# Final layer-norm phase rewritten: unrolled tiles, statistics summed on the scalar engine, eight input buffers, stores issued from the sync queue

A Trainium2 kernel in raw Bass, reviewed for correctness before it was run.

## The reference

~~~python
import jax, jax.numpy as jnp
from jax import lax
import numpy as np
D_MODEL = 1024
BATCH = 1
SEQ = 2048
DEPTH = 1
DEC_BATCH = 1
DEC_SEQ = 512
PAST_LEN = 128
MIX_WIDTH = D_MODEL
RET_WIDTH = MIX_WIDTH // 2
RET_HEADS = 4
RET_DK = RET_WIDTH // RET_HEADS
RET_DV = RET_WIDTH // RET_HEADS
RET_CHUNK = 128
MLA_HEADS = 8
MLA_D_NOPE = 64
MLA_D_ROPE = 32
MLA_D_V = (MIX_WIDTH - RET_WIDTH) // MLA_HEADS
MLA_Q_LORA = D_MODEL // 4
MLA_KV_LORA = D_MODEL // 8
MLA_BLOCK_Q = 128
N_EXPERTS = 16
EXPERT_FF = D_MODEL
EC_CAPACITY_FACTOR = 2
ROPE_BASE = 10000.0
LN_EPS = 1e-5
RMS_EPS = 1e-6
DN_ALPHA = (2.0 * DEPTH) ** 0.25
DN_BETA = (8.0 * DEPTH) ** -0.25
IN_COLS = 4 * RET_WIDTH + MLA_Q_LORA + MLA_KV_LORA + MLA_D_ROPE
kernel_name = "hymba_retnet_mla_ec_moe_encoder"
def layer_norm(x, w, b):
    xf = x.astype(jnp.float32)
    mu = jnp.mean(xf, axis=-1, keepdims=True)
    var = jnp.mean(jnp.square(xf - mu), axis=-1, keepdims=True)
    return ((xf - mu) * lax.rsqrt(var + LN_EPS) * w.astype(jnp.float32) + b.astype(jnp.float32)).astype(x.dtype)
def rms_norm(x, w):
    xf = x.astype(jnp.float32)
    ms = jnp.mean(jnp.square(xf), axis=-1, keepdims=True)
    return (xf * lax.rsqrt(ms + RMS_EPS) * w.astype(jnp.float32)).astype(x.dtype)
def rope(x):
    S, d = x.shape[1], x.shape[-1]
    inv = 1.0 / (ROPE_BASE ** (jnp.arange(0, d, 2, dtype=jnp.float32) / d))
    ang = jnp.arange(S, dtype=jnp.float32)[:, None] * inv[None, :]
    shape = (S,) + (1,) * (x.ndim - 3) + (d // 2,)
    cos = jnp.cos(ang).reshape(shape)
    sin = jnp.sin(ang).reshape(shape)
    xf = x.astype(jnp.float32)
    x1, x2 = xf[..., : d // 2], xf[..., d // 2:]
    return jnp.concatenate([x1 * cos - x2 * sin, x2 * cos + x1 * sin], axis=-1).astype(x.dtype)
def retention_one_direction(q, k, v, log_gamma, strict):
    B, H, S, dk = q.shape
    dv = v.shape[-1]
    C = RET_CHUNK
    n = S // C
    qc = q.reshape(B, H, n, C, dk)
    kc = k.reshape(B, H, n, C, dk)
    vc = v.reshape(B, H, n, C, dv)
    pos = jnp.arange(C, dtype=jnp.float32)
    diff = pos[:, None] - pos[None, :]
    mask = (diff > 0) if strict else (diff >= 0)
    decay = jnp.where(mask[None], jnp.exp(log_gamma[:, None, None] * jnp.maximum(diff, 0.0)[None]), 0.0)
    scores = jnp.einsum('bhncd,bhnmd->bhncm', qc, kc) * decay[None, :, None]
    o_intra = jnp.einsum('bhncm,bhnme->bhnce', scores, vc)
    k_w = jnp.exp(log_gamma[:, None] * (C - 1 - pos)[None, :])
    kv = jnp.einsum('bhncd,bhnce->nbhde', kc * k_w[None, :, None, :, None], vc)
    chunk_decay = jnp.exp(log_gamma * C)[None, :, None, None]
    def step(state, kv_c):
        return chunk_decay * state + kv_c, state
    _, prev = lax.scan(step, jnp.zeros((B, H, dk, dv), q.dtype), kv)
    q_w = jnp.exp(log_gamma[:, None] * (pos + 1.0)[None, :])
    o_cross = jnp.einsum('bhncd,nbhde->bhnce', qc * q_w[None, :, None, :, None], prev)
    return (o_intra + o_cross).reshape(B, H, S, dv)
def bidirectional_retention(q, k, v, log_gamma_fwd, log_gamma_bwd):
    fwd = retention_one_direction(q, k, v, log_gamma_fwd, False)
    flip = lambda t: jnp.flip(t, axis=2)
    bwd = flip(retention_one_direction(flip(q), flip(k), flip(v), log_gamma_bwd, True))
    return fwd + bwd
def mla_attention(q_nope, q_rope, k_nope, k_rope, v):
    B, S, H, _ = q_nope.shape
    nb = S // MLA_BLOCK_Q
    scale = (MLA_D_NOPE + MLA_D_ROPE) ** -0.5
    def to_blocks(t):
        return jnp.moveaxis(t.reshape((B, nb, MLA_BLOCK_Q) + t.shape[2:]), 1, 0)
    def block(args):
        qn, qr = args
        s = (jnp.einsum('bqhd,bkhd->bhqk', qn, k_nope)
             + jnp.einsum('bqhd,bkd->bhqk', qr, k_rope)).astype(jnp.float32) * scale
        p = jax.nn.softmax(s, axis=-1).astype(v.dtype)
        return jnp.einsum('bhqk,bkhd->bqhd', p, v)
    out = lax.map(block, (to_blocks(q_nope), to_blocks(q_rope)))
    return jnp.moveaxis(out, 0, 1).reshape(B, S, H * MLA_D_V)
def token_mixer(x, w_in, ret_decay_fwd, ret_decay_bwd, ret_gn_w, mla_q_norm_w, mla_w_uq,
                mla_kv_norm_w, mla_w_ukv, mla_out_norm_w, w_out):
    B, S, _ = x.shape
    proj = x @ w_in
    sizes = [RET_WIDTH, RET_WIDTH, RET_WIDTH, RET_WIDTH, MLA_Q_LORA, MLA_KV_LORA, MLA_D_ROPE]
    offsets = np.cumsum(sizes)[:-1].tolist()
    rq, rk, rv, rg, cq, ckv, kr = jnp.split(proj, offsets, axis=-1)
    rq = rope(rq.reshape(B, S, RET_HEADS, RET_DK))
    rk = rope(rk.reshape(B, S, RET_HEADS, RET_DK)) * (RET_DK ** -0.5)
    rv = rv.reshape(B, S, RET_HEADS, RET_DV)
    to_bhsd = lambda t: jnp.transpose(t, (0, 2, 1, 3)).astype(jnp.float32)
    o = bidirectional_retention(to_bhsd(rq), to_bhsd(rk), to_bhsd(rv),
                                jax.nn.log_sigmoid(ret_decay_fwd.astype(jnp.float32)),
                                jax.nn.log_sigmoid(ret_decay_bwd.astype(jnp.float32)))
    o = jnp.transpose(o, (0, 2, 1, 3))
    mu = jnp.mean(o, axis=-1, keepdims=True)
    var = jnp.mean(jnp.square(o - mu), axis=-1, keepdims=True)
    o = ((o - mu) * lax.rsqrt(var + LN_EPS)).reshape(B, S, RET_WIDTH) * ret_gn_w.astype(jnp.float32)
    ret_out = jax.nn.silu(rg) * o.astype(x.dtype)
    q = (rms_norm(cq, mla_q_norm_w) @ mla_w_uq).reshape(B, S, MLA_HEADS, MLA_D_NOPE + MLA_D_ROPE)
    q_nope, q_rope = q[..., :MLA_D_NOPE], rope(q[..., MLA_D_NOPE:])
    kv = (rms_norm(ckv, mla_kv_norm_w) @ mla_w_ukv).reshape(B, S, MLA_HEADS, MLA_D_NOPE + MLA_D_V)
    k_nope, v = kv[..., :MLA_D_NOPE], kv[..., MLA_D_NOPE:]
    k_rope = rope(kr)
    mla_out = rms_norm(mla_attention(q_nope, q_rope, k_nope, k_rope, v), mla_out_norm_w)
    return jnp.concatenate([ret_out, mla_out], axis=-1) @ w_out
def expert_choice_moe(x2d, w_router, w_gate, w_up, w_down):
    n, D = x2d.shape
    cap = EC_CAPACITY_FACTOR * n // N_EXPERTS
    affinity = jax.nn.softmax((x2d @ w_router).astype(jnp.float32), axis=-1)
    gates, idx = lax.top_k(affinity.T, cap)
    xe = x2d[idx]
    h = jax.nn.silu(jnp.einsum('ecd,edf->ecf', xe, w_gate)) * jnp.einsum('ecd,edf->ecf', xe, w_up)
    ye = jnp.einsum('ecf,efd->ecd', h, w_down) * gates[..., None].astype(x2d.dtype)
    return jnp.zeros_like(x2d).at[idx.reshape(-1)].add(ye.reshape(-1, D))
def encoder_layer(x, w_in, ret_decay_fwd, ret_decay_bwd, ret_gn_w, mla_q_norm_w, mla_w_uq,
                  mla_kv_norm_w, mla_w_ukv, mla_out_norm_w, w_out, ln1_w, ln1_b,
                  w_router, w_gate, w_up, w_down, ln2_w, ln2_b):
    mix = token_mixer(x, w_in, ret_decay_fwd, ret_decay_bwd, ret_gn_w, mla_q_norm_w, mla_w_uq,
                      mla_kv_norm_w, mla_w_ukv, mla_out_norm_w, w_out)
    x = layer_norm(DN_ALPHA * x + mix, ln1_w, ln1_b)
    B, S, D = x.shape
    moe = expert_choice_moe(x.reshape(B * S, D), w_router, w_gate, w_up, w_down).reshape(B, S, D)
    return layer_norm(DN_ALPHA * x + moe, ln2_w, ln2_b)
def setup_inputs(seed: int = 0) -> dict:
    key = jax.random.key(seed)
    ks = jax.random.split(key, 24)
    f32 = jnp.float32
    nrm = lambda k, shape, scale: jax.random.normal(k, shape, f32) * scale
    decay_base = jnp.asarray(np.log(2.0 ** (5 + np.arange(RET_HEADS)) - 1.0), f32)
    return {
        "x_prompt": nrm(ks[0], (BATCH, SEQ, D_MODEL), 1.0),
        "x_sample": nrm(ks[1], (DEC_BATCH, DEC_SEQ, D_MODEL), 1.0),
        "w_in": nrm(ks[2], (DEPTH, D_MODEL, IN_COLS), D_MODEL ** -0.5),
        "ret_decay_fwd": decay_base[None] + nrm(ks[3], (DEPTH, RET_HEADS), 0.1),
        "ret_decay_bwd": decay_base[None] + nrm(ks[4], (DEPTH, RET_HEADS), 0.1),
        "ret_gn_w": 1.0 + nrm(ks[5], (DEPTH, RET_WIDTH), 0.01),
        "mla_q_norm_w": 1.0 + nrm(ks[6], (DEPTH, MLA_Q_LORA), 0.01),
        "mla_w_uq": nrm(ks[7], (DEPTH, MLA_Q_LORA, MLA_HEADS * (MLA_D_NOPE + MLA_D_ROPE)), MLA_Q_LORA ** -0.5),
        "mla_kv_norm_w": 1.0 + nrm(ks[8], (DEPTH, MLA_KV_LORA), 0.01),
        "mla_w_ukv": nrm(ks[9], (DEPTH, MLA_KV_LORA, MLA_HEADS * (MLA_D_NOPE + MLA_D_V)), MLA_KV_LORA ** -0.5),
        "mla_out_norm_w": 1.0 + nrm(ks[10], (DEPTH, MLA_HEADS * MLA_D_V), 0.01),
        "w_out": nrm(ks[11], (DEPTH, MIX_WIDTH, D_MODEL), MIX_WIDTH ** -0.5 * DN_BETA),
        "ln1_w": 1.0 + nrm(ks[12], (DEPTH, D_MODEL), 0.01),
        "ln1_b": nrm(ks[13], (DEPTH, D_MODEL), 0.01),
        "w_router": nrm(ks[14], (DEPTH, D_MODEL, N_EXPERTS), D_MODEL ** -0.5),
        "w_gate": nrm(ks[15], (DEPTH, N_EXPERTS, D_MODEL, EXPERT_FF), D_MODEL ** -0.5),
        "w_up": nrm(ks[16], (DEPTH, N_EXPERTS, D_MODEL, EXPERT_FF), D_MODEL ** -0.5),
        "w_down": nrm(ks[17], (DEPTH, N_EXPERTS, EXPERT_FF, D_MODEL), EXPERT_FF ** -0.5 * DN_BETA),
        "ln2_w": 1.0 + nrm(ks[18], (DEPTH, D_MODEL), 0.01),
        "ln2_b": nrm(ks[19], (DEPTH, D_MODEL), 0.01),
    }
def reference(x_prompt, x_sample, w_in, ret_decay_fwd, ret_decay_bwd, ret_gn_w, mla_q_norm_w, mla_w_uq,
              mla_kv_norm_w, mla_w_ukv, mla_out_norm_w, w_out, ln1_w, ln1_b, w_router, w_gate, w_up,
              w_down, ln2_w, ln2_b):
    y_prompt = x_prompt
    y_sample = x_sample
    for l in range(DEPTH):
        layer_params = (w_in[l], ret_decay_fwd[l], ret_decay_bwd[l], ret_gn_w[l], mla_q_norm_w[l], mla_w_uq[l],
                        mla_kv_norm_w[l], mla_w_ukv[l], mla_out_norm_w[l], w_out[l], ln1_w[l], ln1_b[l],
                        w_router[l], w_gate[l], w_up[l], w_down[l], ln2_w[l], ln2_b[l])
        y_prompt = encoder_layer(y_prompt, *layer_params)
        y_sample = encoder_layer(y_sample, *layer_params)
    return (y_prompt, y_sample)
_drawn_inputs = setup_inputs
def setup_inputs(seed=0):
    import zlib
    import numpy as np
    out = dict(_drawn_inputs(seed))
    spreads = {}
    factors = {'ret_gn_w': 8.0,
     'mla_q_norm_w': 8.0,
     'mla_kv_norm_w': 7.296,
     'mla_out_norm_w': 8.0,
     'ln1_w': 4.835,
     'ln1_b': 5.082,
     'ln2_w': 5.783,
     'ln2_b': 5.681}
    for name, (base, spread) in spreads.items():
        noise = np.random.default_rng([zlib.crc32(name.encode()), seed]).standard_normal(out[name].shape)
        drawn = base * np.exp(spread * noise) if base else spread * noise
        out[name] = __import__('jax').numpy.asarray(drawn.astype(out[name].dtype))
    for name, factor in factors.items():
        out[name] = (out[name] * factor).astype(out[name].dtype)
    return out
~~~

## The kernel before

This version passed the check below.

Parts that the change does not touch are left out, as marked.

~~~python
from contextlib import ExitStack
import concourse.bass as bass
from concourse import mybir
F32 = mybir.dt.float32
F32R = mybir.dt.float32r
BF16 = mybir.dt.bfloat16
I32 = mybir.dt.int32
ALU = mybir.AluOpType
ACT = mybir.ActivationFunctionType
AX = mybir.AxisListType.X
P = 128
D = 1024
DK = D // P
SEQ_P, SEQ_S = 2048, 512
T = SEQ_P + SEQ_S
NT = T // P
NTP = SEQ_P // P
RH, RD = 4, 128
RW = RH * RD
QL, KVL, KR = 256, 128, 32
LAT = QL + KVL + KR
MH, MN, MV = 8, 64, 64
E, FF = 16, 1024
CAP_P, CAP_S = 2 * SEQ_P // E, 2 * SEQ_S // E
ALPHA = 2.0 ** 0.25
LN_EPS, RMS_EPS = 1e-5, 1e-6
RSCALE = float(RD) ** -0.5
MSCALE = float(MN + KR) ** -0.5
C_ID, C_TRI, C_D1, C_D2 = 0, 128, 256, 384
C_POS = 512
C_KEEP = C_POS + 4
C_IOTA = C_KEEP + 2 * NT
C_TOK = C_IOTA + CAP_P
C_W = C_TOK + 2 * NT
# ... lines 35 to 46 left out
class Core:
# ... lines 48 to 51 left out
    def sem(self, name):
        self.counted.append(self.nc.alloc_semaphore(name))
# ... lines 54 to 58 left out
def setup_phase(c, ctx):
    nc, d = c.nc, c.d
    c.const = ctx.enter_context(nc.sbuf_tensor("const", [P, C_W], F32))
    c.ident = c.const[:, C_ID:C_ID + P]
    c.psum = ctx.enter_context(nc.psum_tensor("psum", [P, 8, 512], F32))
    c.decayT = ctx.enter_context(nc.sbuf_tensor("decayT", [P, RH, P], F32))
    c.kw = ctx.enter_context(nc.sbuf_tensor("kw", [P, RH, 2], F32))
    c.qw = ctx.enter_context(nc.sbuf_tensor("qw", [P, 2, RH], F32))
    c.cd = ctx.enter_context(nc.sbuf_tensor("cd", [P, 2, RH], F32))
    c.lg = ctx.enter_context(nc.sbuf_tensor("lg", [P, 2, RH], F32))
    const_in, ln_steps, exps, tables = (c.sem(n) for n in ("const_in", "ln_steps", "exp_steps", "tables"))
    with ExitStack() as ph:
        sb = lambda n, s, dt=F32: ph.enter_context(nc.sbuf_tensor(n, s, dt))
# ... lines 72 to 126 left out
def split_weights(c, ph, name, src, hi, lo, width, n_stage=2):
    stage = [ph.enter_context(c.nc.sbuf_tensor(f"{name}_stage{b}", [P, width], F32)) for b in range(n_stage)]
# ... lines 129 to 145 left out
def retention_forward_phase(c):
    nc, d = c.nc, c.d
    W = 3 * RW
    with ExitStack() as ph:
        sb = lambda n, s, dt=F32: ph.enter_context(nc.sbuf_tensor(n, s, dt))
# ... lines 151 to 175 left out
        B_Q, B_K, B_V = 2, 3, 4
# ... lines 177 to 190 left out
        with nc.Block() as block:
# ... lines 192 to 284 left out
            def _(a):
# ... lines 286 to 290 left out
                def slot(t, b):
                    before, now, after = edge(t)
                    o = 1 - b
                    if before:
# ... lines 295 to 297 left out
                        a.activation(rec[o][:, 0, :, :], ps[:, 5, :].rearrange("p (h e) -> p h e", h=RH), ACT.Copy
                                     ).then_inc(s["qT_copied"], 1)
                        a.activation(flat(kT[:]), ps[:, 6, :], ACT.Copy).then_inc(s["kT_copied"], 1)
                        a.wait_ge(s["kv_made"], t)
                        a.activation(flat(rec[o][:, 1, :, :]), ps[:, 6, :], ACT.Copy).then_inc(s["kvb_copied"], 1)
                    if after:
                        take_x_hi(t + 1, o)
                    if now:
                        a.wait_ge(s["v_projected"], t + 1)
                        a.activation(flat(v_[b][:]), ps[:, B_V, :], ACT.Copy).then_inc(s["v_copied"], 1)
                take_x_hi(0, 0)
                per_tile(a, slot)
            @block.vector
            def _(v):
# ... lines 312 to 334 left out
                def slot(t, b):
# ... lines 336 to 361 left out
                    if before:
# ... lines 363 to 368 left out
                        v.tensor_tensor(rec[o][:, 2, :, :], ps[:, 7, :].rearrange("p (h e) -> p h e", h=RH),
                                        weighted[:], ALU.add).then_inc(s["o_made"], 1)
                take_x_lo(0, 0)
                per_tile(v, slot)
def retention_backward_phase(c, latents):
# ... lines 374 to 376 left out
    with ExitStack() as ph:
        sb = lambda n, s, dt=F32: ph.enter_context(nc.sbuf_tensor(n, s, dt))
# ... lines 379 to 407 left out
        tile = lambda u: u * -1 + (NT - 1)
        def per_tile(eng, body):
            body(0, 0)
            body(1, 1)
# ... lines 412 to 421 left out
        with nc.Block() as block:
            @block.sync
            def _(sp):
                def load(u, b):
                    sp.dma_start(x[b][:], rows[tile(u)]).then_inc(x_in[b], 16)
                    sp.dma_start(rt[b][:].rearrange("p a n -> p (a n)"), rope_rows[tile(u)]).then_inc(x_in[b], 16)
                    sp.dma_start(rec[b][:].rearrange("p a h e -> p (a h e)"), d["rec"][tile(u)]
                                 ).then_inc(rec_in[b], 16)
# ... lines 430 to 433 left out
                def slot(u, b):
                    before, now, after = edge(u)
                    if not isinstance(u, int) or 0 < u < NT - 1:
                        sp.wait_ge(s["x_turned"], u)
                        sp.wait_ge(s["kr_rotated"], u)
                        sp.wait_ge(s["state_made"], u)
                        sp.wait_ge(s["o_made"], u)
                        load(u + 1, 1 - b)
                    if now:
                        sp.wait_ge(s["ret_made"], u + 1)
                        sp.dma_start(d["ret"][tile(u)], flat(ret[b][:])).then_inc(ret_out[b], 16)
                per_tile(sp, slot)
                for b in range(2):
                    sp.wait_ge(ret_out[b], 16 * (NT // 2))
            @block.tensor
            def _(pe):
                def turn(u, b, arrived):
                    pe.wait_ge(x_in[b], arrived)
                    wait_from_one(pe, s["x_hi_made"], u)
                    wait_from_one(pe, s["x_lo_made"], u)
# ... lines 454 to 497 left out
            def _(a):
                w_make_hi(a)
                def take_x_hi(u, b):
                    a.wait_ge(s["x_turned"], u + 1)
                    a.activation(x_hi[b][:].rearrange("p k n -> p (k n)"),
                                 ps[:, 0:2, :].rearrange("p a n -> p (a n)"), ACT.Copy).then_inc(s["x_hi_made"], 1)
                def slot(u, b):
                    before, now, after = edge(u)
# ... lines 506 to 522 left out
                    if now:
                        a.wait_ge(s["lat_projected"], u + 1)
                        wait_from_one(a, s["var_made"], u)
                        a.activation(junk[:, 0:QL], ps[:, 3, 0:QL], ACT.Square, accum_out=sq[:, 0:1])
                        a.activation(junk[:, QL:QL + KVL], ps[:, 3, QL:QL + KVL], ACT.Square, accum_out=sq[:, 1:2]
                                     ).then_inc(s["squared"], 1)
                        a.wait_ge(s["var_made"], u + 1)
                        wait_from_one(a, s["rstd_made"], u)
                        a.activation(root[:], var[:], ACT.Sqrt).then_inc(s["rooted"], 1)
                take_x_hi(0, 0)
                per_tile(a, slot)
            @block.vector
            def _(v):
# ... lines 536 to 545 left out
                def slot(u, b):
                    before, now, after = edge(u)
                    if now:
                        v.wait_ge(s["crossed"], u + 1)
                        wait_from_one(v, s["o_made"], u)
                        v.tensor_tensor(weighted[:], ps[:, 4, :].rearrange("p (h e) -> p h e", h=RH),
                                        bc(c.qw[:, 1, :], 2, [P, RH, RD]), ALU.mult).then_inc(s["cross_weighted"], 1)
# ... lines 553 to 557 left out
                        v.wait_ge(s["cross_weighted"], u + 1)
                        wait_from_one(v, s["normed"], u)
                        v.tensor_tensor(o[:], rec[b][:, 2, :, :], weighted[:], ALU.add).then_inc(s["o_made"], 1)
                        v.wait_ge(s["state_decayed"], u + 1)
                        v.scalar_tensor_tensor(out=state[1 - b][:], in0=rec[b][:, 1, :, :], scalar=keep,
                                               in1=decayed[:], op0=ALU.mult, op1=ALU.add).then_inc(s["state_made"], 1)
                        v.wait_ge(s["o_made"], u + 1)
                        for h in range(RH):
                            ins = v.bn_stats(bstat[:, h, :], o[:, h, :])
                        ins.then_inc(s["stats"], 1)
                        wait_apart(v, s["stats"], u + 1, s["v_passed"])
                        for h in range(RH):
                            ins = v.bn_aggr(mv[:, h, :], bstat[:, h, :])
                        ins.then_inc(s["aggregated"], 1)
                    if before:
                        v.wait_ge(s["lat_hi_made"], u)
# ... lines 574 to 584 left out
                    if now:
                        v.wait_ge(s["squared"], u + 1)
                        v.wait_ge(s["aggregated"], u + 1)
                        v.tensor_scalar(var[:, 0:RH], mv[:, :, 1], LN_EPS, None, ALU.add)
                        v.tensor_scalar(var[:, RH:RH + 1], sq[:, 0:1], 1.0 / QL, RMS_EPS, ALU.mult, ALU.add)
                        v.tensor_scalar(var[:, RH + 1:RH + 2], sq[:, 1:2], 1.0 / KVL, RMS_EPS, ALU.mult, ALU.add
                                        ).then_inc(s["var_made"], 1)
                        v.wait_ge(s["rooted"], u + 1)
                        v.reciprocal(rstd[:], root[:]).then_inc(s["rstd_made"], 1)
                        v.wait_ge(s["rstd_made"], u + 1)
                        for h in range(RH):
                            ins = v.tensor_scalar(o[:, h, :], o[:, h, :], mv[:, h, 0:1], rstd[:, h:h + 1],
                                                  ALU.subtract, ALU.mult)
                        ins.then_inc(s["normed"], 1)
                        if not isinstance(u, int) or u >= 2:
                            v.wait_ge(s["lat_turned"], u - 1)
# ... lines 601 to 610 left out
                        ins.then_inc(s["kr_turning"], 1)
                        v.wait_ge(s["normed"], u + 1)
                        if not isinstance(u, int) or u >= 2:
                            v.wait_ge(ret_out[b], u * 8 - (0 if b == 0 else 8))
# ... lines 615 to 620 left out
NB = T // 512
SLOTS = 4 * 8 + 2
UNITS = 4 * 8 + 2
BLOCK_OF = [j // 8 for j in range(SLOTS)]
PREP_MISC = 2 * NB + 3 + 1
# ... lines 626 to 654 left out
def attention_phase(c, latents):
# ... lines 656 to 658 left out
    KQ = MN + KR
    with ExitStack() as ph:
        sb = lambda n, s, dt=F32: ph.enter_context(nc.sbuf_tensor(n, s, dt))
# ... lines 662 to 682 left out
        MISC = sum(map(len, misc)) + 1
        ropeT = krT
        def heads(eng, head):
            with eng.Fori(0, MH // 2 - 1) as i:
                head(i * 2, 0, True)
# ... lines 688 to 708 left out
        with nc.Block() as block:
            @block.sync
            def _(sp):
                def load_weights(h):
                    sp.dma_start(wq_raw[:], d["w_uq"][h]).then_inc(s["w_in"], 16)
                    sp.dma_start(wkv_raw[:], d["w_ukv"].rearrange("p (h n) -> h p n", h=MH)[h]).then_inc(s["w_in"], 16)
                load_weights(0)
                sp.wait_ge(s["w_lo_made"], 1)
# ... lines 717 to 830 left out
            def _(a):
                def take(what, b, k, n, h, bank=7):
                    a.wait_ge(s["bank7_filled"], n + 1)
                    if what in ("K", "Q"):
                        cols = slice(512 * k, 512 * (k + 1))
                        dst = (kT if what == "K" else qT)[b][0]
                        a.activation(dst[0:MN, cols], ps[0:MN, bank, :], ACT.Copy).then_inc(s["bank7_hi_taken"], 1)
                    elif what == "V":
                        ts = slice(8 * k, min(8 * k + 8, NT))
                        src = ps[:, bank, 0:(ts.stop - ts.start) * MV].rearrange("p (t e) -> p t e", e=MV)
                        a.activation(vals[b][0][:, ts, 0:MV], src, ACT.Copy).then_inc(s["bank7_hi_taken"], 1)
                    elif what == "row":
                        a.activation(qT[b][0][KQ:KQ + 1, 512 * k:512 * (k + 1)], ps[0:1, 7, :], ACT.Copy, scale=-1.0
                                     ).then_inc(s["bank7_taken"], 1)
                def split_weights_hi(h, prev_v):
                    a.wait_ge(s["w_in"], h * 32 + 32)
                    wait_from_one(a, s["bank7_filled"], prev_v)
                    a.activation(wq[0][:], wq_raw[:], ACT.Copy)
                    a.activation(wkv[0][:], wkv_raw[:], ACT.Copy).then_inc(s["w_hi_made"], 1)
                def exponentials(j, g):
                    a.wait_ge(s["scored"], g + 1)
# ... lines 852 to 854 left out
                    wait_from_one(a, s["lo_made"], g)
                    a.activation(p_raw[:], src, ACT.Exp, scale=MSCALE).then_inc(s["raw_made"], 1)
                for b in range(2):
                    a.activation(kT[b][0][MN:KQ, :], krT[MN:KQ, :], ACT.Copy).then_inc(s["krT_hi_made"], 1)
                split_weights_hi(0, 0)
                for n, (what, k) in enumerate(first_items):
# ... lines 861 to 863 left out
                def head(h, hb, more):
                    if more:
                        split_weights_hi(h + 1, h * MISC + (PREP_MISC - 1))
                    for j, us, ms in slots(h, more):
# ... lines 868 to 874 left out
                        if j in (7, 15, 23, 31, 33):
# ... lines 876 to 879 left out
                            else:
                                wait_from_one(a, s["bank7_filled"], misc_number(h - 1, "out", 4) + 1)
                            a.activation(oT[:], ps[0:MV + 1, 4, :], ACT.Copy).then_inc(s["oT_made"], 1)
                heads(a, head)
            @block.vector
            def _(v):
                def take(what, b, k, n, h, n_hi, hb, bank=7):
# ... lines 887 to 918 left out
                    else:
                        v.wait_ge(s["bank7_filled"], n + 1)
                        src = ps[:, 7, 0:4 * (MV + 1)].rearrange("p (q e) -> p q e", e=MV + 1)
                        v.reciprocal(den[:], src[:, :, MV]).then_inc(s["den_made"], 1)
                        v.wait_ge(s["den_made"], h * NB + (k + 1))
                        ob = (hb + k) % 2
# ... lines 925 to 995 left out
def output_phase(c, aff):
    nc, d, ps = c.nc, c.d, c.psum
    with ExitStack() as ph:
        sb = lambda n, s, dt=F32: ph.enter_context(nc.sbuf_tensor(n, s, dt))
# ... lines 1000 to 1026 left out
        acc_rows = d["acc"].rearrange("(t p) n -> t p n", p=P)
        def per_tile(eng, body):
            body(0, 0)
            body(1, 1)
# ... lines 1031 to 1037 left out
        with nc.Block() as block:
            @block.sync
            def _(sp):
# ... lines 1041 to 1043 left out
                def load_x(u, b):
                    sp.dma_start(x[b][:], rows[u]).then_inc(x_in[b], 16)
                for b in range(2):
                    load_cat(b, b)
                    load_x(b, b)
                sp.dma_start(fw[:], d["feature_w"]).then_inc(s["const_in"], 16)
                sp.dma_start(router[:], d["w_router"].rearrange("(k p) e -> p k e", p=P)).then_inc(s["const_in"], 16)
                sp.dma_start(ln_w[:], d["ln1_w"].partition_broadcast(P)).then_inc(s["const_in"], 16)
                sp.dma_start(ln_b[:], d["ln1_b"].partition_broadcast(P)).then_inc(s["const_in"], 16)
                load_w(sp)
                def slot(u, b):
# ... lines 1055 to 1069 left out
            def _(pe):
                def turn(u, b):
                    pe.wait_ge(s["scaled"], u + 1)
                    wait_from_one(pe, s["weighted"], u)
                    for k in range(DK):
                        ins = pe.transpose(ps[:, k // 4, (k % 4) * P:(k % 4 + 1) * P], cat[b][:, k * P:(k + 1) * P],
# ... lines 1076 to 1107 left out
                pe.wait_ge(w_ready, DK)
                pe.wait_ge(s["const_in"], 64)
                per_tile(pe, slot)
            @block.scalar
            def _(a):
                w_make_hi(a)
                def scale(u, b, arrived):
                    a.wait_ge(cat_in[b], arrived)
                    a.activation(junk[:], cat[b][:, RW:D], ACT.Square, accum_out=sq[:]).then_inc(s["squared"], 1)
                    a.wait_ge(s["ms_made"], u + 1)
                    a.activation(mroot[:], ms[:], ACT.Sqrt).then_inc(s["rooted"], 1)
                    a.wait_ge(s["mrstd_made"], u + 1)
                    a.activation(cat[b][:, RW:D], cat[b][:, RW:D], ACT.Copy, scale=mrstd[:]).then_inc(s["scaled"], 1)
                def make_hi(u, b):
                    a.wait_ge(s["weighted"], u + 1)
                    a.activation(cat_hi[b][:], weighted[:], ACT.Copy).then_inc(s["hi_made"], 1)
                def slot(u, b):
                    if there(u, -2):
# ... lines 1126 to 1132 left out
                    if there(u, -1):
                        a.wait_ge(s["var_made"], u)
                        a.activation(root[:], var[:], ACT.Sqrt).then_inc(s["ln_rooted"], 1)
                    if there(u, 1):
                        make_hi(u + 1, 1 - b)
                    if there(u, -1):
                        a.wait_ge(s["x1_made"], u)
                        if not isinstance(u, int) or u >= 3:
                            a.wait_ge(stored[1 - b], (u - 1) * 16 - (0 if b == 1 else 16))
                        a.activation(x1a[1 - b][:], x1[1 - b][:], ACT.Copy, scale=ALPHA).then_inc(s["alpha_made"], 1)
                scale(0, 0, 32)
                make_hi(0, 0)
# ... lines 1145 to 1148 left out
            def _(g):
                def add_bias(u, b):
                    g.wait_ge(s["ln_weighted"], u + 1)
                    if not isinstance(u, int) or u >= 2:
                        g.wait_ge(stored[b], u * 16 - (0 if b == 0 else 16))
                    g.tensor_tensor(x1[b][:], r[:], ln_b[:], ALU.add).then_inc(s["x1_made"], 1)
                g.wait_ge(s["const_in"], 64)
                add_bias(0, 0)
                add_bias(1, 1)
# ... lines 1158 to 1161 left out
            def _(v):
                w_make_lo(v)
                def rms(u):
                    v.wait_ge(s["squared"], u + 1)
                    v.tensor_scalar(ms[:], sq[:], 1.0 / RW, RMS_EPS, ALU.mult, ALU.add).then_inc(s["ms_made"], 1)
                    v.wait_ge(s["rooted"], u + 1)
                    v.reciprocal(mrstd[:], mroot[:]).then_inc(s["mrstd_made"], 1)
                def weigh(u, b):
                    v.wait_ge(s["turned"], u + 1)
                    wait_from_one(v, s["lo_made"], u)
                    v.tensor_tensor(weighted[:], ps[:, 0:2, :].rearrange("p a (k n) -> p (a k) n", k=4),
                                    bc(fw[:], 2, [P, DK, P]), ALU.mult).then_inc(s["weighted"], 1)
                    v.wait_ge(s["hi_made"], u + 1)
                    v.tensor_tensor(cat_lo[b][:], weighted[:], cat_hi[b][:].bitcast(F32), ALU.subtract
                                    ).then_inc(s["lo_made"], 1)
                def slot(u, b):
                    if there(u, -1):
                        v.wait_ge(s["half0"], u)
                        v.wait_ge(s["half1"], u)
                        v.wait_ge(x_in[1 - b], (u - 1) * 8 + (16 if b == 1 else 8))
                        wait_from_one(v, s["x1_made"], u - 1)
                        v.scalar_tensor_tensor(out=r[:], in0=x[1 - b][:], scalar=ALPHA,
# ... lines 1184 to 1186 left out
                        v.bn_stats(bstat[:, 0, :], r[:, 0:512])
                        v.bn_stats(bstat[:, 1, :], r[:, 512:D]).then_inc(s["stats"], 1)
                        wait_apart(v, s["stats"], u, s["v_passed"])
                        v.bn_aggr(mv[:], bstat[:].rearrange("p a n -> p (a n)")).then_inc(s["aggregated"], 1)
                        v.wait_ge(s["aggregated"], u)
                        v.tensor_scalar(var[:], mv[:, 1:2], LN_EPS, None, ALU.add).then_inc(s["var_made"], 1)
                    if there(u, 1):
                        rms(u + 1)
                    if there(u, -1):
                        v.wait_ge(s["ln_rooted"], u)
                        v.reciprocal(rstd[:], root[:]).then_inc(s["rstd_made"], 1)
                        v.wait_ge(s["rstd_made"], u)
                        v.tensor_scalar(r[:], r[:], mv[:, 0:1], rstd[:], ALU.subtract, ALU.mult
                                        ).then_inc(s["normed"], 1)
                        v.wait_ge(s["normed"], u)
                        v.tensor_tensor(r[:], r[:], ln_w[:], ALU.mult).then_inc(s["ln_weighted"], 1)
                    if there(u, -2):
                        v.wait_ge(s["routed"], u - 1)
                        v.tensor_copy(aff[:, bass.ds((u - 2) * E, E)], ps[:, 6, 0:E]).then_inc(s["logits_taken"], 1)
                    if there(u, 1):
                        weigh(u + 1, 1 - b)
                v.wait_ge(s["const_in"], 64)
                rms(0)
                weigh(0, 0)
# ... lines 1211 to 1216 left out
                v.wait_ge(s["exped"], 1)
                v.tensor_reduce(total[:], affv, AX, ALU.add).then_inc(s["total_made"], 1)
                v.wait_ge(s["total_made"], 1)
                v.reciprocal(rtotal[:], total[:]).then_inc(s["rtotal_made"], 1)
                v.wait_ge(s["rtotal_made"], 1)
                v.tensor_tensor(affv, affv, bc(rtotal[:], 2, [P, NT, E]), ALU.mult)
def routing_phase(c, aff, slot_no, vals):
    nc, d, ps = c.nc, c.d, c.psum
    G = 2 * E
    with ExitStack() as ph:
        sb = lambda n, s, dt=F32: ph.enter_context(nc.sbuf_tensor(n, s, dt))
# ... lines 1228 to 1237 left out
        BITS = 30
        STEPS = 6
# ... lines 1240 to 1242 left out
        TRI = c.const[:, C_TRI:C_TRI + P]
        with nc.Block() as block:
# ... lines 1245 to 1255 left out
            def _(v):
# ... lines 1257 to 1312 left out
                BIG = 4096.0
# ... lines 1314 to 1327 left out
def moe_phase(c, slot_no, vals):
    nc, d, ps = c.nc, c.d, c.psum
    CH = 2048
    SL = CAP_P + CAP_S
    ST = [(0, P), (1, P), (2, CAP_S)]
    STEPS, CHUNKS = 6, 12
    NF = FF // P
    TURNS = [(0, 2), (0, 6), (1, 1), (1, 3), (1, 6), (2, 0), (2, 2), (2, 5)]
    with ExitStack() as ph:
        sb = lambda n, s, dt=F32: ph.enter_context(nc.sbuf_tensor(n, s, dt))
# ... lines 1338 to 1355 left out
        s = {n: c.sem("e_" + n) for n in names}
        def experts(eng, body):
            with eng.Fori(0, E - 1) as e:
                body(e, True)
            body(E - 1, False)
        def chunk_source(e, n):
# ... lines 1362 to 1366 left out
            return d["w_down"][e].rearrange("(k p) n -> p k n", p=P)[:, 4 * g:4 * g + 4, 512 * half:512 * (half + 1)]
        def shaped(tile, n):
            return tile[:].rearrange("p (k f) -> p k f", k=8 if n < 8 else 4)
        with nc.Block() as block:
# ... lines 1371 to 1477 left out
            def _(a):
                def make_hi(e, step):
                    for n in (2 * step, 2 * step + 1):
                        a.wait_ge(raw_in[n % 4], e * 48 + 16 * (n // 4 + 1))
                        a.activation(w_hi[n % 4][:], raw[n % 4][:], ACT.Copy).then_inc(s["hi_made"], 1)
                def take_turned(e, k):
                    a.wait_ge(s["turned"], e * DK + (k + 1))
# ... lines 1485 to 1494 left out
                def ahead(e, step, more):
# ... lines 1496 to 1498 left out
                    elif more:
                        used(a, e, step)
                        make_hi(e + 1, step - 4)
                def used(eng, e, step):
                    if step < 4:
                        eng.wait_ge(s["up_scored"], e * NF + (2 * step + 2))
                    else:
                        eng.wait_ge(s["y_scored"], e * 6 + 3 * (step - 3))
                def body(e, more):
                    for step in range(4):
# ... lines 1509 to 1566 left out
                        v.tensor_copy(idx[rows, sts], idx_next[rows, sts])
                        ins = v.tensor_copy(gate[rows, sts], gate_next[rows, sts])
                    ins.then_inc(s["kept"], 1)
                    v.wait_ge(s["kept"], e + 1)
                def take_turned(e, k):
                    v.wait_ge(s["xT_hi_made"], e * DK + (k + 1))
                    v.tensor_tensor(xT[1][:, k, :], ps[:, 7 if k % 2 == 0 else 3, 0:SL],
                                    xT[0][:, k, :].bitcast(F32), ALU.subtract).then_inc(s["xT_lo_made"], 1)
                def body(e, more):
                    for step in range(4):
                        for ff in range(2):
                            f = 2 * step + ff
                            v.wait_ge(s["silued"], e * NF + (f + 1))
                            v.wait_ge(s["up_scored"], e * NF + (f + 1))
                            wait_from_one(v, s["h_lo_made"], e * NF + f)
                            v.tensor_tensor(h32[:], gated[ff][:], ps[:, 2 + ff, 0:SL], ALU.mult
                                            ).then_inc(s["h32_made"], 1)
                            v.wait_ge(s["h32_made"], e * NF + (f + 1))
                            v.tensor_copy(hT[0][:, f, :], h32[:]).then_inc(s["h_hi_made"], 1)
                            v.wait_ge(s["h_hi_made"], e * NF + (f + 1))
                            v.tensor_tensor(hT[1][:, f, :], h32[:], hT[0][:, f, :].bitcast(F32), ALU.subtract
                                            ).then_inc(s["h_lo_made"], 1)
                        if step == 1 and more:
                            make_hots(e + 1)
                        if step == 3:
                            keep_lists(e)
                            if more:
                                take_lists(e + 1)
                        make_lo(e, step + 2)
                    if more:
                        make_lo(e + 1, 0)
                        for k in range(DK):
                            take_turned(e + 1, k)
                        make_lo(e + 1, 1)
                v.tensor_copy(iota[:], c.const[:, C_IOTA:C_IOTA + CAP_P]).then_inc(s["iota_made"], 1)
                v.wait_ge(s["iota_made"], 1)
                make_hots(0)
                take_lists(0)
                make_lo(0, 0)
                make_lo(0, 1)
                for k in range(DK):
                    take_turned(0, k)
                experts(v, body)
def final_norm_phase(c):
    nc, d = c.nc, c.d
    R = 4
    with ExitStack() as ph:
        sb = lambda n, s, dt=F32: ph.enter_context(nc.sbuf_tensor(n, s, dt))
        ln_w, ln_b = sb("ln2_w", [P, D]), sb("ln2_b", [P, D])
        x = [sb(f"xf{b}", [P, D]) for b in range(R)]
        z = [sb(f"zf{b}", [P, D]) for b in range(R)]
        o = [sb(f"of{b}", [P, D]) for b in range(R)]
        bstat = [sb(f"bstatf{b}", [P, 2, 6]) for b in range(R)]
        mv = [sb(f"mvf{b}", [P, 2]) for b in range(R)]
        var, root, rstd, shift = ([sb(f"{n}{b}", [P, 1]) for b in range(R)] for n in
                                  ("varf", "rootf", "rstdf", "shiftf"))
        x_in = [c.sem(f"f_x_in{b}") for b in range(R)]
        out = [c.sem(f"f_out{b}") for b in range(R)]
        names = "const_in stats aggregated var_made rooted rstd_made shift_made normed weighted o_made v_passed".split()
        s = {n: c.sem("f_" + n) for n in names}
        rows = d["acc"].rearrange("(t p) n -> t p n", p=P)
        out_rows = d["out"].rearrange("(t p) n -> t p n", p=P)
        def tiles(eng, *stages):
            with eng.Fori(0, NT // R) as i:
                for step in range(R + len(stages) - 1):
                    for back, stage in enumerate(stages):
                        if 0 <= step - back < R:
                            stage(i, step - back, i * R + (step - back))
        with nc.Block() as block:
            @block.sync
            def _(sp):
                sp.dma_start(ln_w[:], d["ln2_w"].partition_broadcast(P)).then_inc(s["const_in"], 16)
                sp.dma_start(ln_b[:], d["ln2_b"].partition_broadcast(P)).then_inc(s["const_in"], 16)
                for r in range(R):
                    sp.dma_start(x[r][:], rows[r]).then_inc(x_in[r], 16)
                with sp.Fori(1, NT // R) as i:
                    for r in range(R):
                        sp.wait_ge(s["normed"], i * R + (r - R + 1))
                        sp.dma_start(x[r][:], rows[i * R + r]).then_inc(x_in[r], 16)
            @block.scalar
            def _(a):
                def take_root(i, r, t):
                    a.wait_ge(s["var_made"], t + 1)
                    a.activation(root[r][:], var[r][:], ACT.Sqrt).then_inc(s["rooted"], 1)
                def normalise(i, r, t):
                    a.wait_ge(out[r], i * 16)
                    a.wait_ge(s["shift_made"], t + 1)
                    a.activation(z[r][:], x[r][:], ACT.Identity, scale=rstd[r][:], bias=shift[r][:]
                                 ).then_inc(s["normed"], 1)
                tiles(a, take_root, normalise)
            @block.vector
            def _(v):
                v.wait_ge(s["const_in"], 32)
                def stats(i, r, t):
                    v.wait_ge(x_in[r], i * 16 + 16)
                    v.bn_stats(bstat[r][:, 0, :], x[r][:, 0:512])
                    v.bn_stats(bstat[r][:, 1, :], x[r][:, 512:D]).then_inc(s["stats"], 1)
                    wait_apart(v, s["stats"], t + 1, s["v_passed"])
                    v.bn_aggr(mv[r][:], bstat[r][:].rearrange("p a n -> p (a n)")).then_inc(s["aggregated"], 1)
                    v.wait_ge(s["aggregated"], t + 1)
                    v.tensor_scalar(var[r][:], mv[r][:, 1:2], LN_EPS, None, ALU.add).then_inc(s["var_made"], 1)
                def scale_and_shift(i, r, t):
                    v.wait_ge(s["rooted"], t + 1)
                    v.reciprocal(rstd[r][:], root[r][:]).then_inc(s["rstd_made"], 1)
                    v.wait_ge(s["rstd_made"], t + 1)
                    v.scalar_tensor_tensor(out=shift[r][:], in0=mv[r][:, 0:1], scalar=-1.0, in1=rstd[r][:],
                                           op0=ALU.mult, op1=ALU.mult).then_inc(s["shift_made"], 1)
                def weigh(i, r, t):
                    v.wait_ge(s["normed"], t + 1)
                    v.tensor_tensor(z[r][:], z[r][:], ln_w[:], ALU.mult).then_inc(s["weighted"], 1)
                tiles(v, stats, scale_and_shift, weigh)
            @block.gpsimd
            def _(g):
                g.wait_ge(s["const_in"], 32)
                def tile(i, r, t):
                    g.wait_ge(s["weighted"], t + 1)
                    g.wait_ge(out[r], i * 16)
                    g.tensor_tensor(o[r][:], z[r][:], ln_b[:], ALU.add).then_inc(s["o_made"], 1)
                    g.wait_ge(s["o_made"], t + 1)
                    g.dma_start(out_rows[t], o[r][:]).then_inc(out[r], 16)
                tiles(g, tile)
                for r in range(R):
                    g.wait_ge(out[r], 16 * (NT // R))
def build(nc, shapes, phases=99):
    d = {}
    for name, shape in shapes.items():
        d[name] = nc.dram_tensor("in_" + name, shape, F32, kind="ExternalInput").ap()
    d["out"] = nc.dram_tensor("out", (T, D), F32, kind="ExternalOutput").ap()
    d["ret"] = nc.dram_tensor("ret", (NT, P, RW), F32, kind="Internal").ap()
    d["o"] = nc.dram_tensor("o", (NT, P, MH, MV), F32, kind="Internal").ap()
    d["x1"] = nc.dram_tensor("x1", (T, D), F32, kind="Internal").ap()
    d["acc"] = nc.dram_tensor("acc", (T, D), F32, kind="Internal").ap()
    d["rec"] = nc.dram_tensor("rec", (NT, P, 3 * RW), F32, kind="Internal").ap()
    c = Core(nc, d)
    with ExitStack() as ctx:
        setup_phase(c, ctx)
        if phases >= 1:
            retention_forward_phase(c)
        if phases >= 2:
            c.clear_semaphores()
            kv_side = ctx.enter_context(ExitStack())
            lat = [kv_side.enter_context(nc.sbuf_tensor(n, sh, dt)) for n, sh, dt in (
                ("cq_hi", [P, 2, T], F32R), ("cq_lo", [P, 2, T], F32R), ("ckv_hi", [P, T], F32R),
                ("ckv_lo", [P, T], F32R), ("krT", [P, T], F32))]
            retention_backward_phase(c, lat)
        if phases >= 3:
            attention_phase(c, lat)
            kv_side.close()
            c.clear_semaphores()
        if phases >= 4:
            aff, slot_no = (ctx.enter_context(nc.sbuf_tensor(n, [P, NT * E], F32)) for n in ("aff", "slot_no"))
            vals = ctx.enter_context(nc.sbuf_tensor("vals", [P, NT, E, 5], BF16))
            output_phase(c, aff)
        if phases >= 5:
            routing_phase(c, aff, slot_no, vals)
        if phases >= 6:
            c.clear_semaphores()
            moe_phase(c, slot_no, vals)
        if phases >= 7:
            final_norm_phase(c)
def constants():
    import numpy as np
    p = np.arange(P, dtype=np.float32)
    c = np.zeros((P, C_W), np.float32)
    c[:, C_ID:C_ID + P] = np.eye(P)
    c[:, C_TRI:C_TRI + P] = p[:, None] <= p[None, :]
    c[:, C_D1:C_D1 + P] = np.maximum(p[None, :] - p[:, None], 0)
    c[:, C_D2:C_D2 + P] = np.maximum(p[:, None] - p[None, :], 0)
# ... lines 1735 to 1754 left out
    return {"consts": c, "rope_tok": rope_tok, "rope_kr": rope_kr, "rope_qT": rope_qT}
def lay_out(x_prompt, x_sample, w_in, ret_decay_fwd, ret_decay_bwd, ret_gn_w, mla_q_norm_w, mla_w_uq,
            mla_kv_norm_w, mla_w_ukv, mla_out_norm_w, w_out, ln1_w, ln1_b, w_router, w_gate, w_up, w_down,
            ln2_w, ln2_b):
# ... lines 1759 to 1783 left out
~~~

## The change

The change rewrites the last normalisation so that the scalar engine forms the row sum and the centred sum of squares through `accum_out`, in place of `bn_stats` and `bn_aggr` on the vector engine. The vector engine then needs only two full-width fused passes per tile: `(x - mean) * w`, then `* rstd + b`. GpSimd drops out of the phase, and the stores move to the sync queue. The tile loop is fully unrolled, with eight input buffers so that loads run well ahead, and per-tile statistics are kept in columns of `[P, NT]` tensors.

~~~diff
--- before.py
+++ after.py
@@ -1608,86 +1608,101 @@
                     take_turned(0, k)
                 experts(v, body)
 def final_norm_phase(c):
     nc, d = c.nc, c.d
-    R = 4
+    R, S = 8, 4
     with ExitStack() as ph:
         sb = lambda n, s, dt=F32: ph.enter_context(nc.sbuf_tensor(n, s, dt))
         ln_w, ln_b = sb("ln2_w", [P, D]), sb("ln2_b", [P, D])
         x = [sb(f"xf{b}", [P, D]) for b in range(R)]
-        z = [sb(f"zf{b}", [P, D]) for b in range(R)]
-        o = [sb(f"of{b}", [P, D]) for b in range(R)]
-        bstat = [sb(f"bstatf{b}", [P, 2, 6]) for b in range(R)]
-        mv = [sb(f"mvf{b}", [P, 2]) for b in range(R)]
-        var, root, rstd, shift = ([sb(f"{n}{b}", [P, 1]) for b in range(R)] for n in
-                                  ("varf", "rootf", "rstdf", "shiftf"))
+        z = [sb(f"zf{b}", [P, D]) for b in range(2)]
+        o = [sb(f"of{b}", [P, D]) for b in range(S)]
+        summing = [sb(f"summing{b}", [P, D]) for b in range(2)]
+        squaring = [sb(f"squaring{b}", [P, D]) for b in range(2)]
+        total, negmean, sumsq, root, rstd = (sb(n, [P, NT]) for n in ("totalf", "negmeanf", "sumsqf", "rootf", "rstdf"))
+        eps = sb("epsf", [P, 1])
         x_in = [c.sem(f"f_x_in{b}") for b in range(R)]
-        out = [c.sem(f"f_out{b}") for b in range(R)]
-        names = "const_in stats aggregated var_made rooted rstd_made shift_made normed weighted o_made v_passed".split()
+        out = [c.sem(f"f_out{b}") for b in range(S)]
+        names = "w_in b_in eps_made summed mean_made squared rooted rstd_made weighted o_made".split()
         s = {n: c.sem("f_" + n) for n in names}
         rows = d["acc"].rearrange("(t p) n -> t p n", p=P)
         out_rows = d["out"].rearrange("(t p) n -> t p n", p=P)
-        def tiles(eng, *stages):
-            with eng.Fori(0, NT // R) as i:
-                for step in range(R + len(stages) - 1):
-                    for back, stage in enumerate(stages):
-                        if 0 <= step - back < R:
-                            stage(i, step - back, i * R + (step - back))
+        at = lambda tile, t: tile[:, t:t + 1]
         with nc.Block() as block:
             @block.sync
             def _(sp):
-                sp.dma_start(ln_w[:], d["ln2_w"].partition_broadcast(P)).then_inc(s["const_in"], 16)
-                sp.dma_start(ln_b[:], d["ln2_b"].partition_broadcast(P)).then_inc(s["const_in"], 16)
-                for r in range(R):
-                    sp.dma_start(x[r][:], rows[r]).then_inc(x_in[r], 16)
-                with sp.Fori(1, NT // R) as i:
-                    for r in range(R):
-                        sp.wait_ge(s["normed"], i * R + (r - R + 1))
-                        sp.dma_start(x[r][:], rows[i * R + r]).then_inc(x_in[r], 16)
+                def load(t):
+                    sp.dma_start(x[t % R][:], rows[t]).then_inc(x_in[t % R], 16)
+                load(0)
+                load(1)
+                sp.dma_start(ln_w[:], d["ln2_w"].partition_broadcast(P)).then_inc(s["w_in"], 16)
+                sp.dma_start(ln_b[:], d["ln2_b"].partition_broadcast(P)).then_inc(s["b_in"], 16)
+                for t in range(2, R):
+                    load(t)
+                for t in range(NT):
+                    if t + R < NT:
+                        sp.wait_ge(s["weighted"], t + 1)
+                        load(t + R)
+                    sp.wait_ge(s["o_made"], t + 1)
+                    sp.dma_start(out_rows[t], o[t % S][:]).then_inc(out[t % S], 16)
+                for b in range(S):
+                    sp.wait_ge(out[b], 16 * (NT // S))
             @block.scalar
             def _(a):
-                def take_root(i, r, t):
-                    a.wait_ge(s["var_made"], t + 1)
-                    a.activation(root[r][:], var[r][:], ACT.Sqrt).then_inc(s["rooted"], 1)
-                def normalise(i, r, t):
-                    a.wait_ge(out[r], i * 16)
-                    a.wait_ge(s["shift_made"], t + 1)
-                    a.activation(z[r][:], x[r][:], ACT.Identity, scale=rstd[r][:], bias=shift[r][:]
-                                 ).then_inc(s["normed"], 1)
-                tiles(a, take_root, normalise)
+                def add_up(t):
+                    a.wait_ge(x_in[t % R], 16 * (t // R + 1))
+                    a.activation(summing[t % 2][:], x[t % R][:], ACT.Copy, accum_out=at(total, t)
+                                 ).then_inc(s["summed"], 1)
+                add_up(0)
+                a.wait_ge(s["eps_made"], 1)
+                for t in range(NT):
+                    if t + 1 < NT:
+                        add_up(t + 1)
+                    if t >= 1:
+                        a.wait_ge(s["squared"], t)
+                        a.activation(at(root, t - 1), at(sumsq, t - 1), ACT.Sqrt, scale=1.0 / D, bias=eps[:]
+                                     ).then_inc(s["rooted"], 1)
+                    a.wait_ge(s["mean_made"], t + 1)
+                    a.activation(squaring[t % 2][:], x[t % R][:], ACT.Square, bias=at(negmean, t),
+                                 accum_out=at(sumsq, t)).then_inc(s["squared"], 1)
+                a.wait_ge(s["squared"], NT)
+                a.activation(at(root, NT - 1), at(sumsq, NT - 1), ACT.Sqrt, scale=1.0 / D, bias=eps[:]
+                             ).then_inc(s["rooted"], 1)
             @block.vector
             def _(v):
-                v.wait_ge(s["const_in"], 32)
-                def stats(i, r, t):
-                    v.wait_ge(x_in[r], i * 16 + 16)
-                    v.bn_stats(bstat[r][:, 0, :], x[r][:, 0:512])
-                    v.bn_stats(bstat[r][:, 1, :], x[r][:, 512:D]).then_inc(s["stats"], 1)
-                    wait_apart(v, s["stats"], t + 1, s["v_passed"])
-                    v.bn_aggr(mv[r][:], bstat[r][:].rearrange("p a n -> p (a n)")).then_inc(s["aggregated"], 1)
-                    v.wait_ge(s["aggregated"], t + 1)
-                    v.tensor_scalar(var[r][:], mv[r][:, 1:2], LN_EPS, None, ALU.add).then_inc(s["var_made"], 1)
-                def scale_and_shift(i, r, t):
+                def mean(t):
+                    v.wait_ge(s["summed"], t + 1)
+                    v.tensor_scalar(at(negmean, t), at(total, t), -1.0 / D, None, ALU.mult).then_inc(s["mean_made"], 1)
+                def scale(t):
                     v.wait_ge(s["rooted"], t + 1)
-                    v.reciprocal(rstd[r][:], root[r][:]).then_inc(s["rstd_made"], 1)
+                    v.reciprocal(at(rstd, t), at(root, t)).then_inc(s["rstd_made"], 1)
+                def weigh(t):
+                    v.wait_ge(s["mean_made"], t + 1)
+                    if t >= 2:
+                        v.wait_ge(s["o_made"], t - 1)
+                    v.scalar_tensor_tensor(out=z[t % 2][:], in0=x[t % R][:], scalar=at(negmean, t), in1=ln_w[:],
+                                           op0=ALU.add, op1=ALU.mult).then_inc(s["weighted"], 1)
+                def shift(t):
+                    v.wait_ge(s["weighted"], t + 1)
                     v.wait_ge(s["rstd_made"], t + 1)
-                    v.scalar_tensor_tensor(out=shift[r][:], in0=mv[r][:, 0:1], scalar=-1.0, in1=rstd[r][:],
-                                           op0=ALU.mult, op1=ALU.mult).then_inc(s["shift_made"], 1)
-                def weigh(i, r, t):
-                    v.wait_ge(s["normed"], t + 1)
-                    v.tensor_tensor(z[r][:], z[r][:], ln_w[:], ALU.mult).then_inc(s["weighted"], 1)
-                tiles(v, stats, scale_and_shift, weigh)
-            @block.gpsimd
-            def _(g):
-                g.wait_ge(s["const_in"], 32)
-                def tile(i, r, t):
-                    g.wait_ge(s["weighted"], t + 1)
-                    g.wait_ge(out[r], i * 16)
-                    g.tensor_tensor(o[r][:], z[r][:], ln_b[:], ALU.add).then_inc(s["o_made"], 1)
-                    g.wait_ge(s["o_made"], t + 1)
-                    g.dma_start(out_rows[t], o[r][:]).then_inc(out[r], 16)
-                tiles(g, tile)
-                for r in range(R):
-                    g.wait_ge(out[r], 16 * (NT // R))
+                    if t >= S:
+                        v.wait_ge(out[t % S], 16 * (t // S))
+                    v.scalar_tensor_tensor(out=o[t % S][:], in0=z[t % 2][:], scalar=at(rstd, t), in1=ln_b[:],
+                                           op0=ALU.mult, op1=ALU.add).then_inc(s["o_made"], 1)
+                v.memset(eps[:], LN_EPS).then_inc(s["eps_made"], 1)
+                mean(0)
+                v.wait_ge(s["w_in"], 16)
+                for t in range(NT):
+                    if t + 1 < NT:
+                        mean(t + 1)
+                    weigh(t)
+                    if t >= 1:
+                        if t == 1:
+                            v.wait_ge(s["b_in"], 16)
+                        scale(t - 1)
+                        shift(t - 1)
+                scale(NT - 1)
+                shift(NT - 1)
 def build(nc, shapes, phases=99):
     d = {}
     for name, shape in shapes.items():
         d[name] = nc.dram_tensor("in_" + name, shape, F32, kind="ExternalInput").ap()
~~~

## The check

The check is the build for the chip, then a run in the instruction-level simulator with its race detector on. The run must end, and the outputs must be finite and agree with the reference within bounds. The ways it can end:

A. it passes
B. a data race: two accesses to the same memory (SBUF, PSUM or DRAM) that nothing orders, a PSUM bank conflict among them
C. a semaphore race: a wait that different increments can meet, or an increment or clear that is not ordered with a wait and can change what the wait sees
D. deadlock or hang: instructions wait on each other for ever, whether the build finds the cycle, the simulator stops, or the run times out
E. NaN or inf turns up in an output or on the way
F. wrong values: finite, but they differ from the reference by more than the check allows
G. a read of memory that was never written or still holds another tile's data, or an access out of bounds
H. the build refuses the kernel: no space, an operand or instruction that the hardware rules do not allow, or a check of the builder such as low-precision accumulation
I. the chip stops the program with an error

## The review, before the run

Only `final_norm_phase` changes. NT = 20, R = 8 and S = 4, and every loop is unrolled.

**Input buffers `x[t % 8]` (least trusted).** The sync queue writes them. Tile t has three readers: `add_up(t)` on ACT, the `ACT.Square` pass on ACT, and `weigh(t)` on the vector engine. The refill is guarded only by `sp.wait_ge(s["weighted"], t + 1)` before `load(t + R)`.

What `weighted >= t + 1` proves:
- `weigh(t)` waits on `mean_made >= t + 1` and, for t >= 2, on `o_made >= t - 1`.
- `mean(t + 1)` precedes it on the vector engine and waits on `summed >= t + 2`. So `add_up(t)` and `add_up(t + 1)` are finished.
- On ACT, iteration t issues `add_up(t + 1)`, then the root of t - 1, then the wait on `mean_made`, and only then Square(t). Square(t) therefore comes after everything that `weighted` covers.

For t = 0, `load(8)` overwrites `x[0]` once `weighted >= 1`. At that point `summed` is known to be 2, but nothing says `squared >= 1`. Square(0) and `weigh(0)` both hang off `mean_made` and run side by side.

For t >= 1, sync has also passed `o_made >= t` in its previous iteration. That gives `rooted >= t`, and hence `squared >= t`, which covers Square(t - 1). Square(t) needs `squared >= t + 1`.

The gap exists for every refill, t = 0 to 11. `squared` reaches the vector engine through `rooted` in `scale(t)`, which comes after `weigh(t)`. In simulated time Square probably reads first, so values would likely be right. No semaphore orders the read and the write, however. The old code waited on `normed`, which came after both its readers of `x`.

**Checked and found safe**
- `x_in[b]`: the next load on the same semaphore follows ACT's wait, through `summed`, `mean_made` and `weighted`. Targets are `16 * (t // R + 1)`.
- `summing[t % 2]`: `mean_made >= t + 1` in iteration t proves `add_up(t)` finished before `add_up(t + 2)`.
- `squaring[t % 2]`: `a.wait_ge(s["squared"], t)` covers the reuse.
- `z[t % 2]`: `weigh(t)` waits on `o_made >= t - 1`, so `shift(t - 2)` has read it.
- `o[t % 4]`: `shift(t)` waits on `out[t % S] >= 16 * (t // S)`, the store of t - 4. The final wait is 80 = 16 × 5 stores.
- `total`, `negmean`, `sumsq`, `root`, `rstd`: one column per tile, and each producer is waited on, same-engine cases included. The Trainium skill's "VectorE: DVE Perf Modes" says the pipeline flush does not protect such reads; the code supplies waits.
- `eps`: the memset is ordered by `eps_made`. The weights have separate semaphores, each waited to 16.
- Deadlock: the store of t - 4 is issued long before `shift(t)` needs it. `load(t + 8)` itself waits only on `weigh(t)`, and for t >= 1 it stands behind the `o_made >= t` wait of the trip before. The last root and shift are handled after the loops.
- Space: about 80 KiB per partition for this phase. Semaphores rise from 19 to 22.
- Operands: all start at partition 0. Per-partition scalars are fp32 `[P, 1]`.
- Numerics: a centred second moment, sqrt then reciprocal, in fp32. It matches the reference formula.

**Remaining doubts.** `ACT.Copy` with `accum_out` does not appear in the code shown, though "ScalarE activation tables" says the accumulator works whichever table is read. The total semaphore count cannot be seen in full.

Chances: A 11%, B 82%, C 2%, D 1%, E 0.5%, F 1%, G 0.5%, H 2%, I 0%.

Forecast: B

## The result

The version failed with a data race.

~~~text
RaceCondition: Single-core race (core 0)
WRITE(xf0) without proper synchronization with prior op READ(xf0) which is Activation instruction #1741, but this WRITE is only synchronized with Activation instructions through #1740. The current op is SDMA packets on HWDGE queue of SP (qSPDynamicHW) engines 0,1,2,3,4,5,6,7,8,9,10,11,12,13,14,15 (#531 on engine 0).
Prior Instruction I-12387 : ACT Activation wait:S[f_mean_made]>=1 out=[dt.float32@squaring0_set:[[1024, 128], [1, 1024]], dt.float32@sumsqf_set:[[20, 128], [1, 1]]] in=[dt.float32@xf0_set:[[1024, 128], [1, 1024]], dt.float32@negmeanf_set:[[20, 128], [1, 1]], 1, 0] func=ActivationFunctionType.Square  update:S[f_squared]++1
Current Instruction I-12312 :  SP DMACopy wait:S[f_weighted]>=1 out=[dt.float32@xf0_set:[[1024, 128], [1, 1024]]] in=[dt.float32@acc_set+1048576:[[1024, 128], [1, 1024]]] queue=qSPDynamicHW mode=Copy oob_is_err=True cce_op=AluOpType.bypass single_packet=False ant_dge_precooked=True  update:S[f_x_in0]+=16
~~~

## The repair

A later version passed the same check. Against the failing version:

~~~diff
--- before.py
+++ after.py
@@ -1635,18 +1635,19 @@
                 load(0)
                 load(1)
                 sp.dma_start(ln_w[:], d["ln2_w"].partition_broadcast(P)).then_inc(s["w_in"], 16)
                 sp.dma_start(ln_b[:], d["ln2_b"].partition_broadcast(P)).then_inc(s["b_in"], 16)
                 for t in range(2, R):
                     load(t)
                 for t in range(NT):
                     if t + R < NT:
                         sp.wait_ge(s["weighted"], t + 1)
+                        sp.wait_ge(s["squared"], t + 1)
                         load(t + R)
                     sp.wait_ge(s["o_made"], t + 1)
                     sp.dma_start(out_rows[t], o[t % S][:]).then_inc(out[t % S], 16)
                 for b in range(S):
                     sp.wait_ge(out[b], 16 * (NT // S))
             @block.scalar
             def _(a):
                 def add_up(t):
                     a.wait_ge(x_in[t % R], 16 * (t // R + 1))
~~~

## Why

**The fault.** `load(t + R)` refills `x[t % R]` behind one wait, `sp.wait_ge(s["weighted"], t + 1)`. Tile t has three readers in that buffer: `add_up(t)` and the `ACT.Square` pass on the scalar engine, and `weigh(t)` on the vector engine. The semaphore `weighted` is raised only by `weigh`. Nothing that `weigh(t)` waited for implies that Square(t) has finished.

**The message, traced.** The written tensor is `xf0` and the source is `acc_set+1048576`. That offset is 8 × 128 × 1024 elements, so the write is `load(8)`, issued in the sync loop at t = 0 with its printed wait `S[f_weighted]>=1`. The prior read has `func=ActivationFunctionType.Square`, reads `xf0`, writes `squaring0` and waits for `S[f_mean_made]>=1`. That is Square(0).

1. The scalar engine runs `add_up(0)`, then `add_up(1)` in trip 0, then Square(0).
2. The vector engine runs `mean(0)`, then `mean(1)`, which waits for `summed` to reach 2, then `weigh(0)`.
3. `weigh(0)` raises `weighted` to 1, and the sync queue may issue `load(8)`.

The chain from the write back to the scalar engine thus ends at the increment of `add_up(1)`. Square(0) is the next activation in code order. This fits the report, which names the read as #1741 and says that the write is synchronised only "through #1740".

**Later trips.** For t ≥ 1 the sync queue has already passed `sp.wait_ge(s["o_made"], t + 1)` of the trip before. That wait proves `o_made >= t`, hence `rstd_made`, `rooted` and `squared` of at least t. Square(t) needs t + 1. By the code, each of the 12 refills, t = 0 to 11, lacks this ordering. The run reports only the first of them.

**The repair.** The single added line is `sp.wait_ge(s["squared"], t + 1)` before `load(t + R)`. Only the Square activations raise `squared`, once per tile and in order on one engine, so the value t + 1 means that Square(t) is complete. `add_up(t)` is covered too: Square(t) waits for `mean_made >= t + 1`, which follows `summed >= t + 1`. For t = 0 the `weighted` wait stays necessary, because `squared` says nothing about the vector engine's read in `weigh(0)`. With both waits, all three readers precede the write.

This cures the fault and does not merely silence the check: it adds the missing dependency for every refill. It closes no cycle. Of the sync queue's work, Square(t) needs the weights, the tiles up to t + 1 and, through `mean(t)` and the earlier `shift(t - 3)`, the stores up to that of t - 7. All of these are issued before the wait on Square(t). The later version passed the same check.

**Lines without a part in it.** The waits on `o_made` and `out`, the alternating `z`, `summing` and `squaring` tiles and the `[P, NT]` statistics columns are unchanged by the repair.

**How the old code was covered.** There the refill waited on `normed`. That was raised by the scalar engine's last read of `x`, which came after `shift_made` and so after the vector engine's statistics. One wait covered both engines because one read was downstream of the other. In the new code Square(t) and `weigh(t)` are siblings below `mean_made`.

**Not settled.** The run does not show whether on a chip the DMA's bytes would have reached `xf0` before Square(0) had read it, nor what the outputs would have been.

## On a chip

The hazard is real on a chip: the Trainium skill's "Trainium Architecture — The Big Picture" says that engines run in parallel, synchronise only through semaphores, and that unsynchronised access to the same memory is a real hazard. If the refill landed early, Square(t) would sum squares partly or wholly over tile t + 8, and the rows of tile t would get a wrong `rstd`. Nothing shown says how often this would happen, and the DMA's latency may often hide it.

## The review in hindsight

The review forecast the right letter and named the exact pair. The deciding step was to list all three readers of `x[t % 8]` and ask what `weighted >= t + 1` proves about each. Its sentence "At that point `summed` is known to be 2, but nothing says `squared >= 1`" is the report's "through #1740" against #1741.

It also did not stop at the first refill. It worked out that the `o_made` wait of the trip before gives only `squared >= t`, one short of what is needed. That shows why the trailing store wait does not rescue the later refills, and why the repair's wait belongs inside the loop.

The comparison with the old wait on `normed` was sound as well. The remark that values "would likely be right" was marked as a probability, and no run tested it.

## What to carry to other kernels

When a rewrite changes which engines read a buffer, list every reader again and check that the refill's wait proves each of them finished. A semaphore raised by one reader covers a second reader on another engine only if the raising reader is ordered after the second has finished; two readers on different engines merely released by the same semaphore need a wait for each, or a wait on something ordered after both. Count the value that other waits imply for the same trip: here a neighbouring wait gave t where t + 1 was needed.
